# A change to a kernel

A Trainium2 kernel in Tile. Each change is traced through the code before it is run; then its result is given, and at the end why.

## The inputs

From the reference program:

~~~python
D_MODEL = 1024
BATCH = 1
SEQ = 512
DEPTH = 1
CHUNK = 64
MEM_LEN = 256
CONV_DIM = D_MODEL
CONV_WIDTH = 3
SB_HEADS = 16
SB_HEAD_DIM = 64
SB_DIM = SB_HEADS * SB_HEAD_DIM
SB_BLOCK = 128
X_HEADS = 4
X_HEAD_DIM = 256
X_DIM = X_HEADS * X_HEAD_DIM
N_BRANCH = 3
D_FF = 4 * D_MODEL
EPS = 1e-6
IN_SPLITS = [CONV_DIM, CONV_DIM, CONV_DIM, SB_DIM, SB_DIM, SB_DIM, X_DIM, N_BRANCH * D_MODEL]
IN_COLS = int(sum(IN_SPLITS))
DEPTH_2 = 2
HEAD_DIM = 64
H_A = D_MODEL // (2 * HEAD_DIM)
A_PREV_CHUNKS = 8
MAX_REL_DIST = 256
H_B = D_MODEL // (2 * HEAD_DIM)
H_B_KV = H_B // 4
B_WINDOW = 128
B_PREV_CHUNKS = B_WINDOW // CHUNK
ATTN_PROJ = 3 * H_A * HEAD_DIM + H_B * HEAD_DIM + 2 * H_B_KV * HEAD_DIM
D_INNER = 2 * D_MODEL
SSM_HEAD_DIM = 64
SSM_HEADS = D_INNER // SSM_HEAD_DIM
SSM_GROUPS = 4
SSM_STATE = 128
SSM_CONV = 4
SSD_CHUNK = 64
SSM_CONV_CH = D_INNER + 2 * SSM_GROUPS * SSM_STATE
SSM_PROJ = D_INNER + SSM_CONV_CH + SSM_HEADS
FFN_CONV = 3
def setup_inputs(seed=0):
    out = dict(first_inputs(seed))
    for name, value in second_inputs(seed + 1).items():
        if name != "x":
            out[name + "_2"] = value
    return out
def setup_inputs(seed=0):
    import zlib
    import numpy as np
    out = dict(_drawn_inputs(seed))
    spreads = {}
    factors = {'g_mem': 8.0,
     'q_norm_g': 8.0,
     'k_norm_g': 8.0,
     'g_mlp': 2.67,
     'relpos_table_2': 114.864,
     'q_norm_a_2': 26.733,
     'k_norm_a_2': 25.725,
     'q_norm_b_2': 25.92,
     'k_norm_b_2': 27.817,
     'sinks_2': 7.637,
     'ssm_conv_b_2': 20.656,
     'ffn_conv_b_2': 32.77,
     'norm_ffn_2': 8.0,
     'ssm_a_log_2': 25.368,
     'ssm_d_2': 26.99,
     'ssm_norm_2': 43.091,
     'ssm_dt_bias_2': 6.883}
    for name, (base, spread) in spreads.items():
        noise = np.random.default_rng([zlib.crc32(name.encode()), seed]).standard_normal(out[name].shape)
        drawn = base * np.exp(spread * noise) if base else spread * noise
        out[name] = __import__('jax').numpy.asarray(drawn.astype(out[name].dtype))
    for name, factor in factors.items():
        out[name] = (out[name] * factor).astype(out[name].dtype)
    return out
~~~

## The kernel

This version passes the check below. Parts that the changes do not touch are left out, as marked.

~~~python
import heapq
from contextlib import ExitStack
import concourse.bass as bass
import concourse.tile as tile
from concourse import mybir
from concourse._compat import with_exitstack
from concourse.masks import make_identity
F32 = mybir.dt.float32
F32R = mybir.dt.float32r
AF = mybir.ActivationFunctionType
ALU = mybir.AluOpType
AX = mybir.AxisListType
# ... lines 13 to 16 left out
NT = 4
D = 1024
KD = 8
# ... lines 20 to 33 left out
TABLES = {AF.Exp: "exp", AF.Ln: "exp", AF.Silu: "silu", AF.Sigmoid: "sigmoid"}
COLS = {}
_n = 0
for _name, _w in (
    ("gmem", 8), ("gmix", 8), ("gmlp", 8), ("gm0", 8), ("gm1", 8), ("gf0", 8), ("gf1", 8),
    ("conv", 24), ("fcw0", 66), ("fcw1", 66), ("fcb0", 22), ("fcb1", 22), ("scw", 96), ("scb", 24),
    ("xqg", 2), ("xkg", 2), ("qag", 1), ("kag", 1), ("qbg", 1), ("kbg", 1), ("sink", 8),
# ... lines 41 to 45 left out
class Job:
    def __init__(self, pieces, nk, nc, run, pre=None):
# ... lines 48 to 51 left out
        self.pre = pre
        self.speed = 0.6
        self.source = None
        self.after = None
# ... lines 56 to 58 left out
def kernel_body(ctx: ExitStack, tc: tile.TileContext, ins: dict, out: bass.AP, parts=(1, 2, 3, 4, 5)):
# ... lines 60 to 65 left out
    class pe:
        @staticmethod
        def matmul(o, lhsT, rhs, **kw):
            n = rhs.free_size()
            now[0] += max(n / 2400.0 + 0.003, 0.108) if rhs.dtype == F32R else max(n / 600.0, 0.2)
            nc.tensor.matmul(o, lhsT=lhsT, rhs=rhs, **kw)
# ... lines 72 to 75 left out
    class Engine:
        def __init__(self, real, fixed, rate, chained=False):
            self.real = real
            self.fixed = fixed
            self.rate = rate
            self.chained = chained
            self.free = 0.0
            self.table = None
        def __getattr__(self, name):
            fn = getattr(self.real, name)
            if name in ("dma_start", "preload_act_table_set"):
                return fn
            def call(*args, **kw):
                o = kw["out"] if "out" in kw else args[0]
                t = max(self.free, now[0], done[0] if self.chained else 0.0)
                table = TABLES.get(kw.get("func"))
                if table and table != self.table:
                    self.table = table
                    t += 1.3
                n = o.free_size() / (2 if name == "tensor_scalar" else 1)
                self.free = t + self.fixed + n / self.rate
                done[0] = max(done[0], self.free)
                return fn(*args, **kw)
            return call
    act = Engine(nc.scalar, 0.16, 1400.0)
    dve = Engine(nc.vector, 0.13, 960.0)
    pool = Engine(nc.gpsimd, 0.25, 500.0, True)
    def lighter(a, b, more):
        return b if max(b.free, now[0]) + more < a.free else a
    def spawn(gen, delay=0.0):
        count[0] += 1
        heapq.heappush(tasks, (now[0] + delay, count[0], gen))
    def step():
        ready, n, gen = heapq.heappop(tasks)
# ... lines 110 to 119 left out
    cp = ctx.enter_context(tc.tile_pool(name="const", bufs=1))
    wp = ctx.enter_context(tc.tile_pool(name="w", bufs=1))
    up = ctx.enter_context(tc.tile_pool(name="u8", bufs=14))
# ... lines 123 to 138 left out
    def bank(tag, nm="p"):
        while not room(tag):
# ... lines 141 to 148 left out
        freed[tag].append(max(done[0], now[0]))
    def hand_over():
        live["g"] -= 1
        live["t"] += 1
    def u8(nm, dt=F32):
        return up.tile([128, 2048], dt, tag="u8", name=nm)
    def t2(nm, dt=F32, n=512):
        return tp.tile([128, n], dt, tag="t2", name=nm)
    def small(nm, n=8):
        return sm.tile([128, n], F32, tag=f"s{n}", name=nm)
    def r3(ap, a):
        return ap.rearrange("p (a b) -> p a b", a=a)
    def f(ap):
        return ap.bitcast(F32)
    def by_head(q):
        z = qp.tile([128, 256], F32, tag="qz", name="qz")
        pool.tensor_tensor(out=r3(z, 2), in0=q.rearrange("p (o t) -> p o t", o=1).to_broadcast([128, 2, 128]),
                           in1=halves.rearrange("p (g o) -> p g o", o=1).to_broadcast([128, 2, 128]), op=ALU.mult)
        return z
    ident = cp.tile([128, 128], F32, tag="ident", name="ident")
    cmask = cp.tile([128, 128], F32, tag="cmask", name="cmask")
    smask = cp.tile([128, 128], F32, tag="smask", name="smask")
    mhalf = cp.tile([128, 8], F32, tag="mhalf", name="mhalf")
    onesf = cp.tile([128, 128], F32, tag="onesf", name="onesf")
    one = cp.tile([128, 1], F32, tag="one", name="one")
    halves = cp.tile([128, 2], F32, tag="halves", name="halves")
    cols = cp.tile([128, NCOLS], F32, tag="cols", name="cols")
    def col(name, i=0, n=1):
        return cols[:, COLS[name] + i:COLS[name] + i + n]
    def setup_consts():
# ... lines 179 to 181 left out
        for i in range(2):
            dve.memset(halves[64 * i:64 * i + 64, i:i + 1], 1.0)
            dve.memset(halves[64 - 64 * i:128 - 64 * i, i:i + 1], 0.0)
# ... lines 185 to 191 left out
    def pump():
        while tasks and tasks[0][0] <= now[0]:
            step()
    def drain():
        while tasks:
            step()
    def until(ready):
        limit = now[0] + 500.0
        while not ready():
# ... lines 201 to 205 left out
    def vacant():
        while not room("t"):
            yield 0.3
    class Flow:
# ... lines 210 to 215 left out
        def stages(self, n, fns):
            for k, (fn, g) in enumerate(zip(fns, self.gaps)):
                when = getattr(fn, "when", None)
                while self.at[k] < n or not room(*getattr(fn, "need", ("t", 0))) or (when and not when()):
# ... lines 220 to 223 left out
        def run(self, units):
            while units:
                while self.count - self.at[-1] >= self.cap:
                    yield 0.3
                spawn(self.stages(self.count, units.pop(0)))
# ... lines 229 to 234 left out
    def load(i):
        if i >= len(jobs) or i in raws or jobs[i].pieces is None:
# ... lines 237 to 239 left out
        for lo, hi, ap in j.pieces:
            sp.dma_start(out=r[:, :, lo:hi], in_=ap.rearrange("(k p) c -> p k c", p=128))
        raws[i] = r
    late = []
    def split_hi(i, c):
        j = jobs[i]
        if c == 0:
            for n in (i, i + 1):
                if n < len(jobs) and jobs[n].ahead is not None:
                    jobs[n].ahead()
                    jobs[n].ahead = None
            if j.prefetch is not None:
                j.prefetch(i)
            load(i)
            load(next((n for n in range(i + 1, len(jobs)) if jobs[n].pieces is not None), i))
# ... lines 255 to 260 left out
        if j.after is not None:
# ... lines 262 to 265 left out
    def split_lo():
        while late:
            late.pop(0)()
    class W:
        def __init__(self, i):
            self.i = i
        def get(self, k, c0, c1):
            j = jobs[self.i]
            kq = max(1, 512 // j.nc)
            h, l = split[self.i][k // kq]
            o = (k % kq) * j.nc
            return h[:, o + c0:o + c1], l[:, o + c0:o + c1]
# ... lines 278 to 280 left out
    def run_jobs():
        chunks = [(i, c) for i, j in enumerate(jobs) for c in range(max(1, j.nk * j.nc // 512))]
        st = {"n": 0, "used": 0}
        def more(limit, upto=None):
            while limit > 0 and st["n"] < len(chunks):
                i, c = chunks[st["n"]]
                if upto is not None and i > upto:
                    return
                if upto is None and st["used"] - freed_chunks[0] >= WB:
# ... lines 290 to 295 left out
        for i, j in enumerate(jobs):
            if j.pre is not None:
                j.pre()
# ... lines 299 to 312 left out
    def mm3(ps, sh, sl, mh, ml, first, last):
        pe.matmul(ps, lhsT=sh, rhs=mh, start=first, stop=False)
        pe.matmul(ps, lhsT=sh, rhs=ml, start=False, stop=False)
        pe.matmul(ps, lhsT=sl, rhs=mh, start=False, stop=last)
    class Feat:
# ... lines 318 to 324 left out
        def part(self, i):
            if i not in self.parts:
                self.parts[i] = (u8(f"{self.nm}h{i}", F32R), u8(f"{self.nm}l{i}", F32R))
            return self.parts[i]
        def at(self, k, a=0, b=None):
            b = self.n if b is None else b
# ... lines 331 to 333 left out
        def mark(self, k, a=0, b=None):
            for t in range(a, self.n if b is None else b, 128):
                self.got.add((k, t))
        def ready(self, k, a, b):
            return all((k, t) in self.got for t in range(a, b, 128))
        def rd(self, k, a=0, b=None):
            b = self.n if b is None else b
# ... lines 341 to 344 left out
        def put(self, k, src, a=0, b=None, tag=None):
            if len(src.shape) == 3:
# ... lines 347 to 350 left out
                if self.gain:
                    y = r3(t2("xg"), 4)
                    dve.tensor_tensor(out=y, in0=src, in1=col(self.gain, k, 4).rearrange("p (q o) -> p q o", o=1)
# ... lines 354 to 369 left out
    def jobA(wap, c0, X, evac, width=256, pieces=None, pre=None, between=None):
        nf = (width + 127) // 128
        def run(w):
            quota[0] = 2
            x = X()
            ps = {}
            def part(ft, ks):
# ... lines 377 to 379 left out
                for k in ks:
                    wh, wl = w.get(k, ft * 128, ft * 128 + m)
                    xh, xl = x.rd(k)
                    mm3(ps[ft][0:m], wh, wl, xh, xl, k == 0, k == KD - 1)
            lo, hi = range(0, 4), range(4, KD)
            if between is None:
                for ft in range(nf):
                    for k in range(0, KD, 2):
                        part(ft, range(k, k + 2))
                        if k + 2 == KD:
# ... lines 390 to 392 left out
            else:
                part(0, lo)
                yield
                part(1, lo)
                yield
                yield
                part(0, hi)
# ... lines 400 to 403 left out
                part(1, hi)
# ... lines 405 to 408 left out
        if pieces is None:
            pieces = [(0, width, wap[:, c0:c0 + width])]
        jobs.append(Job(pieces, KD, width, run, pre))
    def jobB(wap, r0, nk, c0, X, k0, state, first, last, evac, ntt=NT, width=512, pre=None):
        def run(w):
            x = X()
            quota[0] = ntt if first and not last else 2
            for tt in range(ntt):
                if first:
                    state[tt] = bank("g", "gb")
                ps = state[tt][:, 0:width]
                for k in range(nk):
                    wh, wl = w.get(k, 0, width)
                    xh, xl = x.rd(k0 + k, tt * 128, tt * 128 + 128)
                    mm3(ps, xh, xl, wh, wl, first and k == 0, last and k == nk - 1)
# ... lines 424 to 430 left out
        jobs.append(Job([(0, width, wap[r0:r0 + nk * 128, c0:c0 + width])], nk, width, run, pre))
        if ntt < NT:
            jobs[-1].speed = 1
    def projB(wap, r0, nk, c0, X, evac, ntt=NT, pre=None, k0=0, cut=None, mid=None):
        state = {}
        n = 0
        for m in cut or [4] * (nk // 4):
            jobB(wap, r0 + n * 128, m, c0, X, k0 + n, state, n == 0, n + m == nk, evac, ntt, 512,
                 pre if n == 0 else mid)
            n += m
# ... lines 441 to 450 left out
    def scaled_add(ps, scale, tt, half):
        xa = x_half(tt, half)
        dve.scalar_tensor_tensor(out=xa, in0=ps, scalar=scale[:, tt:tt + 1], in1=xa, op0=ALU.mult, op1=ALU.add)
# ... lines 454 to 517 left out
    def seven(wap, r0, nk, H, scale):
# ... lines 519 to 524 left out
        def get(nm, i, j):
            if nm not in R:
                R[nm] = u8("b" + nm)
            sp.dma_start(out=r3(R[nm][:, 0:w], hk), in_=dram(i, j))
        def add(nm, i, j):
# ... lines 530 to 564 left out
        after = (add("0", 1, 2), None, add("0", 2, 2), add("1", 1, 2), add("0", 2, 1), None, None)
# ... lines 566 to 615 left out
    def normer(holder, gain, row):
# ... lines 617 to 629 left out
        def scale(tt):
# ... lines 631 to 667 left out
        if tt not in holder["got"]:
# ... lines 669 to 680 left out
    def first_block():
# ... lines 682 to 743 left out
        def head_norm_T(ps, tt, half, dst, gname, rs=None):
# ... lines 745 to 749 left out
            for i in range(2):
                j = t2("hj")
                act.activation(out=j[:, 0:256], in_=ps[:, i * 256:(i + 1) * 256], func=AF.Square, scale=sc,
                               accum_out=ms[:, i:i + 1])
# ... lines 754 to 787 left out
        def v_evac(half):
            def evac(tt, ps):
                if 0 not in vM:
                    vM[0] = u8("vM")
                act.activation(out=vM[0][:, tt * 1024 + half * 512:tt * 1024 + half * 512 + 512], in_=ps,
                               func=AF.Copy, scale=mrs(tt))
            return evac
        def q_evac(half):
            def evac(tt, ps):
                if half not in qT:
                    qT[half] = u8("qT")
                spawn(head_norm_T(ps, tt, half, qT[half], "xqg"))
# ... lines 800 to 802 left out
        for half in range(2):
            projB(ins["w_mem_kv"], 0, KD, half * 512, lambda: M["m"], k_evac(half), ntt=2)
        for half in range(2):
            projB(ins["w_mem_kv"], 0, KD, D + half * 512, lambda: M["m"], v_evac(half), ntt=2)
        jobs[0].pre = start
        for half in range(2):
            projB(w_in, 0, KD, 6 * D + half * 512, lambda: H["h"], q_evac(half), pre=drain if half == 0 else None)
        def cross_units():
            st["ox"] = Feat("ox", KD)
            units = []
            for h in range(4):
                pT = {}
                for tt in range(4):
                    c = {}
                    def s0(h=h, tt=tt, c=c):
# ... lines 818 to 824 left out
                        dve.tensor_reduce(out=m, in_=S, axis=AX.X, op=ALU.max, negate=True)
                        c["s"] = (S, m)
                    def s0b(c=c):
                        S, m = c["s"]
                        e = t2("xe")
                        den = small("xd", 1)
                        act.activation(out=e[:, 0:256], in_=S, func=AF.Exp, bias=m, accum_out=den)
                        rel("t")
                        c["e"], c["d"] = e, den
                    def s0c(c=c):
                        e, den = c["e"], c["d"]
                        dve.reciprocal(out=den, in_=den)
                        dve.tensor_scalar(out=e[:, 0:256], in0=e[:, 0:256], scalar1=den, scalar2=None, op0=ALU.mult)
# ... lines 838 to 846 left out
                    def s2(h=h, tt=tt, c=c, pT=pT):
                        if tt != 3:
                            return
                        for d in range(2):
# ... lines 851 to 854 left out
                            spawn(st["ox"].put(2 * h + d, ps, tag="t"))
# ... lines 856 to 860 left out
        def sv_evac(half):
            def evac(tt, ps):
                if half not in v:
                    v[half] = u8(f"v{half}")
                act.copy(v[half][:, tt * 512:(tt + 1) * 512], ps)
            return evac
        def start_cross():
            drain()
            act.preload_act_table_set("natural_log_exp_and_others")
            spawn(cross_units())
        for half in range(2):
            projB(w_in, 0, KD, 5 * D + half * 512, lambda: H["h"], sv_evac(half),
                  pre=start_cross if half == 0 else None)
        qk = {}
        def qk_evac(which, p0):
            def evac(ft, ps):
                p = p0 + ft
                if which == 0:
                    if ft == 0:
                        qk[p0] = u8("qk")
                    qk[p] = qk[p0]
                dst = qk[p][:, (which * 2 + ft) * 512:(which * 2 + ft + 1) * 512]
                if which == 0:
                    act.activation(out=dst, in_=ps, func=AF.Copy, scale=0.125)
                else:
                    act.copy(dst, ps)
                    if ft == 1:
                        spawn(sb.run(sb_units(p0)), 1.5)
            return evac
        def sb_units(p0):
            units = []
            for p in (p0, p0 + 1):
                for tt in range(4):
                    c = {}
                    n = (tt + 1) * 128
                    for g in range(2):
# ... lines 897 to 900 left out
                        def sz(p=p, tt=tt, g=g, c=c):
                            if g == 0:
                                i = p % 2
                                c["q"] = by_head(qk[p][:, i * 512 + tt * 128:i * 512 + tt * 128 + 128])
# ... lines 905 to 912 left out
                        def s1(g=g, c=c):
                            z, e = c[g]
                            act.activation(out=e, in_=e, func=AF.Exp)
                            act.activation(out=e, in_=e, func=AF.Ln, bias=one)
# ... lines 917 to 926 left out
                        def s2b(g=g, c=c, hide=hide):
                            act.activation(out=c[g], in_=c[g], func=AF.Exp)
# ... lines 929 to 937 left out
                        def s4(p=p, tt=tt, g=g, c=c):
# ... lines 939 to 948 left out
                            if "osb" not in st:
                                st["osb"] = Feat("osb", KD)
                            spawn(st["osb"].put(p, ps[:, 0:128], tt * 128, tt * 128 + 128, "t"))
# ... lines 952 to 971 left out
        def conv_evac(which, k0):
            def evac(ft, ps):
# ... lines 974 to 978 left out
                elif which == 1:
# ... lines 980 to 982 left out
                    w = [col("conv", 3 * k + i) for i in range(3)]
                    dve.tensor_scalar(out=y, in0=u, scalar1=w[2], scalar2=None, op0=ALU.mult)
                    dve.scalar_tensor_tensor(out=y[:, 1:], in0=u[:, 0:511], scalar=w[1], in1=y[:, 1:],
                                             op0=ALU.mult, op1=ALU.add)
                    dve.scalar_tensor_tensor(out=y[:, 2:], in0=u[:, 0:510], scalar=w[0], in1=y[:, 2:],
                                             op0=ALU.mult, op1=ALU.add)
                    cv["y", k] = y
                else:
                    if k == 0:
                        st["cv"] = Feat("cv", KD)
                    y = cv.pop(("y", k))
                    dve.tensor_mul(y, ps, y)
                    spawn(st["cv"].put(k, y), 0.8)
# ... lines 996 to 1000 left out
        def gate_evac(k0, br):
            def evac(ft, ps):
                k = k0 + ft
                if br == 2:
                    if k % 4 == 0:
                        mg[k // 4] = u8("mg")
# ... lines 1007 to 1015 left out
        def out_evac(k0, br):
            def evac(ft, ps):
# ... lines 1018 to 1021 left out
                pool.tensor_tensor(out=m, in0=m, in1=g, op=ALU.add)
                if br == 0:
                    if k == 0:
                        st["mh"] = Feat("mh", KD)
                    spawn(st["mh"].put(k, m), 2.0)
            return evac
        for i in range(4):
            jobA(w_in, 9 * D + i * 256, lambda: H["h"], gate_evac(2 * i, 2), pre=drain if i == 0 else None)
# ... lines 1030 to 1038 left out
        G = {}
        for half in range(2):
            projB(ins["w_out"], 0, KD, half * 512, lambda: st["mh"], residual(half), pre=load_x if half == 0 else None)
        F = {}
        def up_evac(g, k0):
            def evac(ft, ps):
                if k0 + ft == 0:
                    F[g] = Hidden("ff", KD) if g < 3 else Feat("ff", KD)
# ... lines 1047 to 1050 left out
                def rest():
# ... lines 1052 to 1056 left out
                    F[g].got.add(("r", k0 + ft))
                    yield
                spawn(rest(), 0.8)
            return evac
        def up(g, i, pre=None):
            jobA(ins["w_up"], g * 1024 + i * 256, lambda: G["h"], up_evac(g, 2 * i),
                 between=(lambda: None) if g == 0 and i == 0 else None, pre=pre)
        def down(g):
            return seven(ins["w_down"], g * 1024, KD, lambda: F[g], lambda sign: G["by token"](sign, 2))
# ... lines 1066 to 1068 left out
            p = down(g)
            jobs.append(p[0])
            for i, ps in enumerate((p[1:3], p[3:5], p[5:7], ())):
                up(g + 1, i, (lambda g=g: F[g + 1].work()) if i == 3 and g < 2 else None)
                jobs.extend(ps)
        for half in range(2):
            projB(ins["w_down"], 3 * 1024, KD, half * 512, lambda: F[3],
                  residual(half, True, lambda: G["by token"](1, 2)),
                  pre=(lambda: hooks.update(x=hooks["next1"])) if half == 0 else None)
    def attn(G):
        w = ins["attn_w_in_2"]
        S = {}
        oT = {}
        relB = cp.tile([128, 256], F32, tag="relB", name="relB")
        def load_rel():
            act.dma_start(out=relB, in_=ins["relB"])
        def head_norm(src, nh, dst, tt, gname, dup, key):
            n = nh * 64
            sq = t2("sq")
            rs = rs_of(G, tt)
            sc = small("asc", 1)
            dve.tensor_scalar(out=sc, in0=rs, scalar1=0.125, scalar2=None, op0=ALU.mult)
            act.activation(out=sq[:, 0:n], in_=src, func=AF.Square, scale=sc)
            yield HN[0]
            ms = small("am", 8)
            dve.tensor_reduce(out=ms[:, 0:nh], in_=r3(sq[:, 0:n], nh), axis=AX.X, op=ALU.add)
            r = rstd_of(ms[:, 0:nh], nh, "ar")
            yield HN[1]
            dve.tensor_scalar(out=r, in0=r, scalar1=rs, scalar2=None, op0=ALU.mult)
            y = t2("ay")
# ... lines 1099 to 1113 left out
            act.activation(out=r3(dst[:, 0:np_ * 512], np_)[:, :, tt * 128:tt * 128 + 128],
                           in_=r3(ps[:, 0:np_ * 128], np_), func=AF.Copy, scale=col(gname))
            rel("t")
            S[key, tt] = True
        def ev_norm(key, gname):
            def evac(tt, ps):
                if key not in S:
                    S[key] = u8(key)
                spawn(head_norm(ps, 8, S[key], tt, gname, False, key))
# ... lines 1123 to 1125 left out
        def ev_va(tt, ps):
            if "va" not in S:
                S["va"] = u8("va")
            act.activation(out=S["va"][:, tt * 512:(tt + 1) * 512], in_=ps, func=AF.Copy, scale=rs_of(G, tt))
            S["va", tt] = True
        def ev_kvb(tt, ps):
            if "kb" not in S:
                S["kb"] = u8("kbT")
                S["vb"] = t2("vb")
            act.activation(out=S["vb"][:, tt * 128:(tt + 1) * 128], in_=ps[:, 128:256], func=AF.Copy,
                           scale=rs_of(G, tt))
            S["vb", tt] = True
            spawn(head_norm(ps[:, 0:128], 2, S["kb"], tt, "kbg", True, "kb"))
            pump()
            return True
        def units_of(kind):
            units = []
            for tt in range(NT):
                for pr in range(4):
                    c = {}
                    n = (tt + 1) * 128 if kind == "a" else min(256, (tt + 1) * 128)
                    nb = n // 128
                    t0 = tt + 1 - nb
                    for g in range(2):
                        def sz(pr=pr, tt=tt, c=c, g=g):
                            if g == 0:
                                c["q"] = by_head(S["q" + kind][:, pr * 512 + tt * 128:pr * 512 + tt * 128 + 128])
                        def s0(pr=pr, tt=tt, c=c, g=g, n=n, t0=t0):
                            h = 2 * pr + g
                            q = c["q"][:, g * 128:(g + 1) * 128]
                            S_ = bank("t", "as")[:, 0:n]
                            e = t2("ae")[:, 0:n]
                            m = small("sm", 1)
                            if kind == "a":
                                if tt == 1 and h == 0:
                                    load_bias(0)
                                k = S["ka"][:, pr * 512:pr * 512 + n]
                                pe.matmul(S_, lhsT=q, rhs=k, start=True, stop=True)
                                far = max(0, n - 256)
# ... lines 1165 to 1173 stand in the diff
                                dve.scalar_tensor_tensor(out=e, in0=relB[:, 256 - n:256], scalar=2.0 ** -(h + 1),
                                                         in1=S_, op0=ALU.mult, op1=ALU.add)
                                dve.tensor_reduce(out=m, in_=e, axis=AX.X, op=ALU.max)
                                dve.tensor_scalar(out=m, in0=m, scalar1=col("sink", h), scalar2=-1.0,
                                                  op0=ALU.max, op1=ALU.mult)
                            rel("t")
                            c[g] = (e, m)
                        def s1(pr=pr, c=c, g=g):
                            e, m = c[g]
                            den = small("sd", 1)
                            act.activation(out=e, in_=e, func=AF.Exp, bias=m, accum_out=den)
                            se = None
                            if kind == "b":
                                se = small("se", 1)
                                act.activation(out=se, in_=col("sink", 2 * pr + g), func=AF.Exp, bias=m)
                            c[g] = (e, den, se)
                        def s2(c=c, g=g):
                            e, den, se = c[g]
                            if se is not None:
                                dve.tensor_add(den, den, se)
                            dve.reciprocal(out=den, in_=den)
                            dve.tensor_scalar(out=e, in0=e, scalar1=den, scalar2=None, op0=ALU.mult)
                            c[g] = e
                        def s3(c=c, g=g, n=n, nb=nb):
                            ps = bank("t", "ap")
                            for j in range(nb):
                                pe.transpose(ps[:, j * 128:(j + 1) * 128], c[g][:, j * 128:(j + 1) * 128], ident)
                            p = t2("apT")
                            act.copy(p[:, 0:n], ps[:, 0:n])
                            rel("t")
                            c["p", g] = p
                        def s4(pr=pr, tt=tt, c=c, g=g, nb=nb, t0=t0):
                            if g == 0:
                                return
                            assert ("v" + kind, tt) in S
                            ps = bank("t", "ao")
                            for j in range(nb):
                                for i in range(2):
                                    h = 2 * pr + i
                                    o = (t0 + j) * 512 + h * 64 if kind == "a" else (t0 + j) * 128 + (pr // 2) * 64
                                    vv = S["va" if kind == "a" else "vb"][:, o:o + 64]
# ... lines 1215 to 1217 left out
                            if "o" not in oT:
                                oT["o"] = Feat("oT", KD)
                            spawn(oT["o"].put(pr + (4 if kind == "b" else 0), ps[:, 0:128], tt * 128, tt * 128 + 128, "t"))
                        s0.need, s3.need, s4.need = ("t", 1), ("t", 1), ("t", g)
                        sz.when = lambda tt=tt: ("q" + kind, tt) in S and ("k" + kind, tt) in S
                        if kind == "a":
                            sz.when = lambda tt=tt: ("qa", tt) in S and ("bias", 1) in S
                            s4.when = lambda: "va end" in S
                        units.append((sz, s0, s1, s2, s3, s4))
            return units
        X = lambda: G["h"]
        def load_bias(i):
            S["bias", i] = u8("bias")
            sp.dma_start(out=r3(S["bias", i], 8), in_=ins["skew"][:, :, i * 256:(i + 1) * 256])
        def va_end():
            S["va end"] = True
        def start():
            spawn(Flow(LA[0:5] + (0,), LA[5], LA[6]).run(units_of("b") + units_of("a")), 5.0)
        jobB(w, 0, KD, 2048, X, 0, {}, True, True, ev_kvb, width=256, pre=load_rel)
        projB(w, 0, KD, 1536, X, ev_norm("qb", "qbg"), mid=start)
        projB(w, 0, KD, 512, X, ev_norm("ka", "kag"))
        projB(w, 0, KD, 0, X, ev_norm("qa", "qag"))
        projB(w, 0, KD, 1024, X, ev_va, pre=lambda: load_bias(1))
        wo = ins["attn_w_out_2"]
        O = lambda: oT["o"]
        for half in range(2):
            jobB(wo, 512, 4, half * 512, O, 4, {}, True, True, residual(half, False), pre=va_end)
        for half in range(2):
            jobB(wo, 0, 4, half * 512, O, 0, {}, True, True, residual(half),
                 pre=(lambda: hooks.update(x=hooks["next2"])) if half == 0 else None)
    def conv_silu(ps, R, taps, bias, dst, done):
        g = t2("fg")
        dve.tensor_mul(g, ps, R)
        y = t2("fy") if dst is None else dst
        dve.tensor_scalar(out=y, in0=g, scalar1=taps[-1], scalar2=None, op0=ALU.mult)
        for s in range(1, len(taps)):
            dve.scalar_tensor_tensor(out=y[:, s:], in0=g[:, 0:512 - s], scalar=taps[-1 - s], in1=y[:, s:],
                                     op0=ALU.mult, op1=ALU.add)
        yield CS[0]
        act.activation(out=y, in_=y, func=AF.Silu, bias=bias)
        yield CS[1]
        done(y)
    def conv_ffn(layer, G, nxt):
        w = ins["ffn_w_in_2"][layer]
        wo = ins["ffn_w_out_2"][layer]
        F = {}
        gt = {}
        def gate_evac(k0):
            def evac(ft, ps):
# ... lines 1267 to 1269 left out
                spawn(conv_silu(ps, G["R"], [col(f"fcw{layer}", 3 * k + i) for i in range(3)],
                                col(f"fcb{layer}", k), None, done))
                pump()
            return evac
        def up_evac(k0, g, base):
            def evac(ft, ps):
# ... lines 1276 to 1280 left out
                if g == 2:
                    dve.tensor_mul(y, ps, y)
                    spawn(F[g].put(k - base, y), 0.9)
                    return
                dve.tensor_mul(F[g].slot(k - base), ps, y)
                F[g].got.add(("r", k - base))
            return evac
        groups = ((0, 8), (8, 8), (16, 6))
        X = lambda: G["h"]
        p = []
        for g, (base, n) in enumerate(groups):
            if p:
                jobs.append(p.pop(0))
            for i in range(n // 2):
                k0 = base + 2 * i
                jobA(w, k0 * 128, X, gate_evac(k0), between=between(G) if k0 == 0 else None)
                jobs.extend(p[0:1])
                jobA(w, FF2 + k0 * 128, X, up_evac(k0, g, base),
                     pre=(lambda g=g: F[g].work()) if i == n // 2 - 1 and g < 2 else None)
# ... lines 1300 to 1305 left out
        for half in range(2):
            projB(wo, 16 * 128, 6, half * 512, lambda: F[2], residual(half, True, lambda: G["by token"](1, 1)),
                  cut=[2, 4], pre=(lambda: hooks.update(x=hooks[nxt])) if half == 0 else None)
    def ssm(G):
        w = ins["ssm_w_in_2"]
        wo = ins["ssm_w_out_2"]
        X = lambda: G["h"]
        S = {}
        acs_dram = dp.tile([32, 512], F32, tag="acs", name="acs_dram")
        tot_dram = dp.tile([128], F32, tag="tot", name="tot_dram")
        tok = cp.tile([128, 4, 4, 32], F32, tag="tok", name="tok")
        DT, AC, WJ, EL = 0, 1, 2, 3
        def dt_evac(ft, ps):
            spawn(dt_task(ps))
            pump()
        def dt_task(ps):
# ... lines 1322 to 1336 left out
            dve.tensor_tensor(out=tt4(x), in0=tt4(x),
                              in1=col("dtb", 0, 32).rearrange("p (o h) -> p o h", o=1).to_broadcast([128, 4, 32]),
                              op=ALU.add)
            dve.scalar_tensor_tensor(out=e, in0=x, scalar=-1.0, in1=x, op0=ALU.mult, op1=ALU.max)
            yield 1.5
            act.activation(out=e, in_=e, func=AF.Exp, scale=-1.0)
            a = small("acol", 32)
            act.activation(out=a, in_=col("alog", 0, 32), func=AF.Exp)
            yield 1.2
            dve.tensor_scalar(out=r, in0=e, scalar1=2.0, scalar2=None, op0=ALU.add)
# ... lines 1347 to 1352 left out
            for c in reversed(cs[:-1]):
                dve.scalar_tensor_tensor(out=p, in0=p, scalar=c, in1=r, op0=ALU.add, op1=ALU.mult)
            dve.scalar_tensor_tensor(out=p, in0=p, scalar=1.0, in1=e, op0=ALU.add, op1=ALU.mult)
            yield 2.0
            dve.tensor_scalar(out=x, in0=x, scalar1=0.0, scalar2=None, op0=ALU.max)
            dve.scalar_tensor_tensor(out=tok[:, DT].rearrange("p j h -> p (j h)"), in0=p, scalar=2.0, in1=x,
                                     op0=ALU.mult, op1=ALU.add)
# ... lines 1360 to 1368 left out
            for j in range(4):
                s = slice(j * 128, (j + 1) * 128)
                dve.tensor_tensor_scan(out=acs[q, s], data0=one[q].to_broadcast([32, 128]), data1=p3[q, s],
                                       initial=0.0, op0=ALU.mult, op1=ALU.add)
# ... lines 1373 to 1389 left out
            S["et"] = cp.tile([128, 4, 32], F32, tag="et", name="et")
            for dst, src in ((tok[:, WJ], d), (tok[:, EL], tok[:, AC].rearrange("p j h -> p (j h)")), (S["et"], tb)):
                act.activation(out=dst.rearrange("p j h -> p (j h)"), in_=src, func=AF.Exp)
            yield
        def x_evac(g, f0):
            def evac(ft, ps):
                k = f0 + ft
                ch = g * 4 + k
                if k == 0:
                    S["x", g] = u8("sx")
                def done(y):
                    spawn(rest(y), 0.8)
# ... lines 1402 to 1410 left out
                spawn(conv_silu(ps, G["R"], [col("scw", 4 * ch + i) for i in range(4)], col("scb", ch), None, done))
                pump()
                if k == 3:
                    spawn(ssd_units(g), SD_START[g])
            return evac
        def bc_evac(g):
            def evac(ft, ps):
                ch = 16 + 4 * ft + g
                if ft == 0:
                    S["bc", g] = u8("bc")
                bcT = S["bc", g]
                def done(y):
                    if ft == 1:
                        spawn(rest(), 0.8)
# ... lines 1425 to 1443 left out
                spawn(conv_silu(ps, G["R"], [col("scw", 4 * ch + i) for i in range(4)], col("scb", ch),
# ... lines 1445 to 1447 left out
        def z_evac(g):
            def evac(tt, ps):
                if tt == 0:
                    S["z", g] = u8("sz")
                act.activation(out=S["z", g][:, tt * 512:(tt + 1) * 512], in_=ps, func=AF.Silu,
                               scale=rs_of(G, tt))
# ... lines 1454 to 1457 left out
        def ssd_units(g):
# ... lines 1459 to 1461 left out
            for tt in range(4):
# ... lines 1463 to 1472 left out
                def prep(tt=tt, c=c):
# ... lines 1474 to 1477 left out
                    for i in range(2):
                        for h in range(4):
                            m = c["m", i][:, h * 128:(h + 1) * 128]
                            k = 8 * g + 4 * i + h
                            act.activation(out=m, in_=m, func=AF.Relu, scale=-1.0, bias=tok[:, AC, tt, k:k + 1])
                def decay(tt=tt, c=c):
                    for i in range(2):
                        act.activation(out=c["m", i], in_=c["m", i], func=AF.Exp, scale=-1.0)
                def mask(tt=tt, c=c):
                    x = S["x", g][:, tt * 512:(tt + 1) * 512]
                    y = t2("y")
                    pool.tensor_tensor(out=r3(y, 8), in0=r3(x, 8), in1=bc8(col("dskip", 8 * g, 8)), op=ALU.mult)
# ... lines 1490 to 1547 left out
                def scale(tt=tt, c=c):
# ... lines 1549 to 1574 left out
        def outp(g, last):
            def pre():
# ... lines 1577 to 1579 left out
            for half in range(2):
                projB(wo, g * 512, 4, half * 512, lambda: S["yT", g], residual(half, last),
                      pre=pre if half == 0 else None)
# ... lines 1583 to 1654 left out
    ], axis=1))
# ... lines 1656 to 1680 left out
~~~

## The check

Each version is built for the chip and then run in the instruction-level simulator with its race detector on. The run must end, and the outputs must be finite and agree with the reference within bounds. A version can fail by a data race, a semaphore race, a deadlock, NaN or inf, wrong values, a read of memory that it has not written, or a refusal by the build. The simulator fills memory that was never written with NaN and refuses most reads of bytes that still belong to an earlier tile. Tile gives a tile its slot at its first write; tiles of one tag take their slots in the order in which the code first writes them, while other ready work may be reordered; a deadlock over slots is found when the kernel is built.

## Change 1, to the kernel above

~~~diff
--- before.py
+++ after.py
@@ -1165,9 +1165,8 @@
                                 for lo, hi, i in ((0, far, 0), (far, n, 1)):
                                     if lo < hi:
                                         o = h * 256 + 256 - hi + lo
-                                        dve.tensor_tensor(out=e[:, lo:hi], in0=S_[:, lo:hi],
-                                                          in1=S["bias", i][:, o:o + hi - lo], op=ALU.add)
-                                dve.tensor_reduce(out=m, in_=e, axis=AX.X, op=ALU.max, negate=True)
+                                        dve.tensor_tensor_reduce(out=e[:, lo:hi], in0=S_[:, lo:hi],
+                                                          in1=S["bias", i][:, o:o + hi - lo], scale=-1.0, scalar=3e38 if i==0 or far==0 else m, op0=ALU.add, op1=ALU.min, accum_out=m)
                             else:
                                 o = (pr // 2) * 512 + t0 * 128
                                 pe.matmul(S_, lhsT=q, rhs=S["kb"][:, o:o + n], start=True, stop=True)
~~~

### Trace

1. The diff has one hunk, in `s0` for `kind == "a"`.
   - The loop's `dve.tensor_tensor(... op=ALU.add)` becomes `dve.tensor_tensor_reduce` with `scale=-1.0`, `op0=ALU.add`, `op1=ALU.min`, `accum_out=m`, and `scalar` equal to `3e38` or `m`.
   - The closing `dve.tensor_reduce(... op=ALU.max, negate=True)` is removed.
   - Touched: `e` (tag t2, SBUF), `S_` (bank tag t, PSUM), `S["bias", i]` (u8), `m` (tag s1, [128,1]). No tag, shape or index changes.

2. Loop by hand, `far = max(0, n - 256)`.
   - tt=0: n=128, far=0. The pair (0,0) is skipped and (0,128,1) runs with `far==0`, so the seed is 3e38.
   - tt=1: n=256, far=0, one trip again, seed 3e38.
   - tt=2: n=384, far=128. (0,128,0) is seeded 3e38; (128,384,1) is seeded from `m`.
   - tt=3: n=512, far=256. (0,256,0) is seeded 3e38; (256,512,1) from `m`.

   Is `m` ever read before it is written? The seed is `m` only when i==1 and far>0, and then trip i=0 has already written it. That closes unwritten reads.

3. Is `m` as both `scalar` and `accum_out` an ordering hazard? The second trip reads the [128,1] value which the first wrote on the same engine. The Trainium skill's VectorE page warns that such a same-engine read is stale without a semaphore. Tile tracks tile accesses and emits the wait for this RAW pair. Inside one instruction the seed is consumed before the final accumulator goes out. No race follows.

4. Bias indices: `o = h * 256 + 256 - hi + lo`.
   - tt=3, h=7, i=0: 1792+256-256+0 = 1792, width 256, end 2048.
   - tt=2, h=0, i=0: 256-128 = 128, width 128, end 256.
   - i=1 at tt=2, h=0: hi=384, lo=128, o=0, width 256.
   - tt=0, h=0: o=128, end 256.

   All stay within 2048, as before.

5. Operand legality: in0 is PSUM fp32, in1 is SBUF fp32, out is SBUF. Only one tensor input comes from PSUM, which the PSUM page permits. Pointer scalars do not count towards that limit. The accumulator is fp32. Whether the builder takes a [128,1] `scalar` here is not settled by the printed lines. A refusal remains possible but nothing printed forces it.

6. What value lands in `m`? With `scale=-1.0` and `op1=ALU.min`, the reduction must see -(S+bias) for the result to be -max(S+bias). The two trips combine as min(m1, -x2), so the sign of `m` matches what `negate=True` gave. This part is right.

7. What value lands in `e`? The elementwise result which feeds the reduction is also the one written to `out`. If the scale precedes the reduction, as step 6 needs, then `e` holds -(S+bias), not S+bias. The old code wrote unscaled sums to `e` and negated only the reduced column. Does any reader undo the sign? `s1` reads `act.activation(out=e, in_=e, func=AF.Exp, bias=m, accum_out=den)` with no `scale`. It computes exp(e + m), now exp(-x - max) rather than exp(x - max). The hunk leaves `s1` unchanged, and kind "b" shares it with a positive `e`. Nothing restores the sign.

8. How large does that grow? The kind "a" path has no separate mask in `s0`: matmul, bias add, reduce, `rel("t")`. At tt=0 the 128x128 diagonal block holds future keys, so their exclusion has to sit in `ins["skew"]`, whose construction is left out. An additive mask that excludes a key is a large negative number. Negated, it is large positive. exp of it overflows fp32 once the argument exceeds about 88, giving inf in `e` and in `den`.

9. Following on to `s2`: `dve.reciprocal(out=den, in_=den)` gives 0 from inf, then `e * den` is inf*0 = NaN for masked keys. The transposes and the `s4` matmul carry NaN into `oT`, then into the residual. Were the mask mild, the weights would still be inverted and the values wrong.

10. Removed work: `rel("t")` still follows the last PSUM read, so the bank hand-over keeps its place. The dropped reduce leaves no slot without a writer.

11. Weighing: slots, indices and ordering close. The sign of `e` is met on every schedule, at the first kind "a" unit. With masked keys it should appear first as inf and then NaN. Plain wrong values come second, and a build refusal of the seed operand third. The residual chance of a pass rests on `scale` touching only the accumulator. The forecast is non-finite values.

Verdict before the run: it produces NaN or inf (chance of passing: 14 in 100).

### Result

The version produced NaN or inf.

~~~text
NonfiniteError: dt.float32@ae_11132_set:[[512, 128], [1, 128]]_acted has 4888 nonfinite elements, 29.833984375%
~~~

## Trying a fix

Step 7 found it: `e` holds negated sums, which `s1` exponentiates unnegated. The message's `ae_11132`, 128 by 128, is that Exp's output at tt=0; 4888 of 16384 elements, 29.83 percent, overflowed. The kind "a" Exp must supply the missing minus sign.

~~~diff
--- before.py
+++ after.py
@@ -1181,5 +1181,5 @@
                             e, m = c[g]
                             den = small("sd", 1)
-                            act.activation(out=e, in_=e, func=AF.Exp, bias=m, accum_out=den)
+                            act.activation(out=e, in_=e, func=AF.Exp, bias=m, scale=-1.0 if kind == "a" else 1.0, accum_out=den)
                             se = None
                             if kind == "b":
~~~

ScalarE computes exp(scale * e + bias), so kind "a" gets exp(x - max) from e = -x and m = -max; kind "b" keeps its scale of 1.0. No tile, slot or instruction is added. The remaining risk is the second trip at tt=2 and tt=3: if the seed `m` is not folded into the minimum, far keys could still overflow. The first unit ran past the build, which favours a pass. Chance of passing: 86 in 100.

The patched version passed the check.

The pass confirms that the sign in `s1` was the fault, and that the second trip's seed from `m` gives values within bounds; the patched version was not run on a chip. The patch cures the fault and keeps the fused add and minimum whole, with no order added. Kind "b" keeps its positive `e` and a scale of 1.0, so the scale of the Exp in `s1` now depends on `kind`. The printed code shows no other place to mend.

## Why change 1 failed

The rule is that `scale=-1.0` in the fused call reaches the elementwise `out` as well as the accumulator, so each reader of `e` has to undo it. The printed code does not define the fused call; that the scale reaches `out` is inferred from the failing run and from the pass once the Exp undoes the sign. Before the change, `negate=True` acted on the reduced column alone and left `e` positive. A chip would be harmed too: the softmax weights are inverted whether or not they overflow, though no chip run is shown.

The trace in hindsight. The forecast was right. Step 7 decided it: nothing restores the sign between the negated `e` and the Exp. Step 8 does not hold as written. It gave the future keys of the diagonal block a large negative entry in `ins["skew"]`, whose construction is left out. All 8128 strictly future keys of a 128x128 block would then overflow, which is more than the nonfinite count in the message. Either not every future key is masked or the mask is not that large; the sign error stands in both cases. The result settles step 11's doubt that `scale` might touch "only the accumulator", and shows that the call built. Step 5's doubt about a [128,1] `scalar` closes as well: the patched version still gives `m` as seed when i==1 and far>0. Step 9's later NaN was not reached; the check stopped at the activation.

To carry over. When a fused elementwise-and-reduce replaces a separate reduce with a negated output, check the sign of the full elementwise output as well as the accumulator, and follow it into every later reader, including one shared with an unchanged branch.
